# A change to a kernel

A Trainium2 kernel in raw Bass for eight cores. Each change is traced through the code before it is run; then its result is given, and at the end why.

## The inputs

From the reference program:

~~~python
D_MODEL = 1024
BATCH = 4
SEQ = 4096
DEPTH = 1
CTX_LEN = 256
GRID_W = 64
HEAD_DIM = 128
N_HEADS_GDN = 4
N_HEADS_RET = 4
W_GDN = N_HEADS_GDN * HEAD_DIM
W_RET = N_HEADS_RET * HEAD_DIM
MIX_WIDTH = W_GDN + W_RET
IN_COLS = 4 * W_GDN + 4 * N_HEADS_GDN + 4 * W_RET
CONV_K = 5
CHUNK = 64
D_FF = ((8 * D_MODEL + 3 * 256 - 1) // (3 * 256)) * 256
ROPE_THETA = 10000.0
ROPE_SEQ_PAIRS = 16
ROPE_ROW_PAIRS = 24
ROPE_COL_PAIRS = 24
HALF = HEAD_DIM // 2
NORM_EPS = 1e-6
def setup_inputs(seed: int = 0) -> dict:
    key = jax.random.key(seed)
    ks = jax.random.split(key, 19)
    f32 = jnp.float32
    def nrm(k, shape, scale):
        return scale * jax.random.normal(k, shape, f32)
    x = nrm(ks[0], (BATCH, SEQ, D_MODEL), 1.0)
    c = nrm(ks[1], (BATCH, D_MODEL), 1.0)
    ctx = nrm(ks[2], (BATCH, CTX_LEN, D_MODEL), 1.0)
    c_ctx = nrm(ks[3], (D_MODEL,), 1.0)
    ada_w = nrm(ks[4], (DEPTH, D_MODEL, 6 * D_MODEL), D_MODEL ** -0.5)
    ada_b = nrm(ks[5], (DEPTH, 6 * D_MODEL), 0.02)
    norm_mix_g = 1.0 + nrm(ks[6], (DEPTH, D_MODEL), 0.05)
    norm_ffn_g = 1.0 + nrm(ks[7], (DEPTH, D_MODEL), 0.05)
    w_in = nrm(ks[8], (DEPTH, D_MODEL, IN_COLS), D_MODEL ** -0.5)
    conv_w = nrm(ks[9], (DEPTH, CONV_K, 3 * W_GDN), CONV_K ** -0.5)
    gdn_a_log = jnp.log(jax.random.uniform(ks[10], (DEPTH, 2, N_HEADS_GDN), f32, 1.0, 16.0))
    dt = jnp.exp(jax.random.uniform(ks[11], (DEPTH, 2, N_HEADS_GDN), f32, math.log(1e-3), math.log(1e-1)))
    gdn_dt_bias = dt + jnp.log(-jnp.expm1(-dt))
    gdn_norm_g = 1.0 + nrm(ks[12], (DEPTH, HEAD_DIM), 0.05)
    heads = jnp.arange(N_HEADS_RET, dtype=f32)
    ret_decay_logit = jnp.log(2.0 ** (5.0 + heads) - 1.0) + nrm(ks[13], (DEPTH, 2, N_HEADS_RET), 0.01)
    ret_norm_g = 1.0 + nrm(ks[14], (DEPTH, HEAD_DIM), 0.05)
    w_out = nrm(ks[15], (DEPTH, MIX_WIDTH, D_MODEL), MIX_WIDTH ** -0.5)
    w_ffn_in = nrm(ks[16], (DEPTH, D_MODEL, 2 * D_FF), D_MODEL ** -0.5)
    w_ffn_out = nrm(ks[17], (DEPTH, D_FF, D_MODEL), D_FF ** -0.5)
    final_g = 1.0 + nrm(ks[18], (D_MODEL,), 0.05)
    return {"x": x, "c": c, "ctx": ctx, "c_ctx": c_ctx, "ada_w": ada_w, "ada_b": ada_b,
            "norm_mix_g": norm_mix_g, "norm_ffn_g": norm_ffn_g, "w_in": w_in, "conv_w": conv_w,
            "gdn_a_log": gdn_a_log, "gdn_dt_bias": gdn_dt_bias, "gdn_norm_g": gdn_norm_g,
            "ret_decay_logit": ret_decay_logit, "ret_norm_g": ret_norm_g, "w_out": w_out,
            "w_ffn_in": w_ffn_in, "w_ffn_out": w_ffn_out, "final_g": final_g}
~~~

## The kernel

This version passes the check below. Parts that the changes do not touch are left out, as marked.

~~~python
import contextlib
import numpy as np
import concourse.bass as bass
import concourse.mybir as mybir
from concourse.bass_utils import run_bass_kernel_spmd
F32 = mybir.dt.float32
BF16 = mybir.dt.bfloat16
U8 = mybir.dt.uint8
AF = mybir.ActivationFunctionType
ALU = mybir.AluOpType
CTX, LAT, DM, HD, C = 256, 4096, 1024, 128, 128
T = CTX + LAT
NCH = T // C
OWN0, OWN1 = 2, 18
NOWN = 16
DFF = 2816
EPS = 1e-6
QS = float(HD) ** -0.5
CB_I, CB_MI, CB_MS, CB_LM, CB_DIST, CB_ONES, NCB = 0, 1, 3, 5, 19, 21, 22
RO_GN, RO_RN, RO_AL, RO_DTB, RO_RL, NRS = 0, 128, 256, 264, 272, 280
RO_FG, RO_B1, RO_B2, NRO = 280, 1304, 2328, 3352
class Signal:
    counting = True
    def __init__(self, sem):
        self.sem = sem
        self.n = 0
        self.value = {}
    def up(self, *keys, by=1):
        self.n += by
        if Signal.counting:
            for k in keys:
                self.value[k] = self.n
        return self.sem, by
    def dma(self, *keys):
        return self.up(*keys, by=16)
    def at(self, *key):
        k = key[0] if len(key) == 1 else key
        if Signal.counting:
            return self.sem, 1
        return self.sem, self.value[k]
class Nothing:
    def then_inc(self, sem, by):
        return self
class Engine:
    def __init__(self, real):
        self.real = real
        self.had = {}
    def wait_ge(self, sem, value):
        if self.real is None or self.had.get(sem.num, 0) >= value:
            return
        self.had[sem.num] = value
        self.real.wait_ge(sem, value)
    def matmul(self, out, lhsT, rhs, start=True, stop=True):
        return self.real.matmul(out, lhsT, rhs, start=start, stop=stop) if self.real else Nothing()
    def transpose(self, out, in_, ident):
        return self.real.transpose(out, in_, ident) if self.real else Nothing()
    def activation(self, out, in_, func, **kw):
        return self.real.activation(out, in_, func, **kw) if self.real else Nothing()
    def copy(self, out, in_):
        return self.real.copy(out, in_) if self.real else Nothing()
    def tensor_copy(self, out, in_):
        return self.real.tensor_copy(out, in_) if self.real else Nothing()
    def tensor_tensor(self, out, a, b, op):
        return self.real.tensor_tensor(out, a, b, op) if self.real else Nothing()
    def tensor_scalar(self, out, a, s1, s2, op0, op1=None):
        if not self.real:
            return Nothing()
        if op1 is None:
            return self.real.tensor_scalar(out, a, s1, None, op0)
        return self.real.tensor_scalar(out, a, s1, s2, op0, op1)
    def scalar_tensor_tensor(self, out, a, s, b, op0, op1):
        return self.real.scalar_tensor_tensor(out, a, s, b, op0, op1) if self.real else Nothing()
    def copy_predicated(self, out, mask, data):
        return self.real.copy_predicated(out, mask, data) if self.real else Nothing()
    def memset(self, out, v):
        return self.real.memset(out, v) if self.real else Nothing()
    def dma_start(self, out, in_):
        return self.real.dma_start(out=out, in_=in_) if self.real else Nothing()
    def drain(self):
        return self.real.drain() if self.real else Nothing()
def interleave(gens):
    gens = list(gens)
    while gens:
        nxt = []
        for g in gens:
            try:
                yield next(g)
                nxt.append(g)
            except StopIteration:
                pass
        gens = nxt
def chain(gs):
    for g in gs:
        yield from g
def delayed(g, n):
    for _ in range(n):
        yield None
    yield from g
def prep_steps(g):
    for k in ("kp", "dec", "nA", "init"):
        yield (k, g, 0)
    for l in range(2, 8):
        yield ("X", g, l)
        yield ("ED", g, l)
def scan_steps(g, j):
    yield ("pk", g, j)
    yield ("pv", g, j)
    if g["full"]:
        yield ("pq", g, j)
    yield ("S", g, j)
def gdn_groups():
    fg = [(0, c0, [0, 1]) for c0 in [0] + list(range(OWN0, OWN1, 2))]
    rg = [(1, c0, [1, 0]) for c0 in [0] + list(range(NCH - 2, OWN0 - 1, -2))]
    out = []
    i = k = 0
    while i < len(fg) or k < len(rg):
        if k < len(rg):
            out.append(rg[k]); k += 1
        if i < len(fg) and k * len(fg) >= i * len(rg):
            out.append(fg[i]); i += 1
    last = {}
    groups = []
    for n, (d, c0, order) in enumerate(out):
        groups.append(dict(n=n, d=d, c0=c0, order=order, t=n % 4, s=n % 8, full=OWN0 <= c0 < OWN1))
    for g in groups:
        g["before"] = []
        for j in g["order"]:
            g["before"].append(last.get(g["d"]))
            last[g["d"]] = g["c0"] + j
    return groups
def gdn_schedule(groups):
    out = []
    prev = []
    for w0 in range(0, len(groups) + 4, 4):
        wave = groups[w0:w0 + 4]
        gens = [delayed(prep_steps(g), i) for i, g in enumerate(wave)]
        for d in range(2):
            sc = [scan_steps(g, j) for g in prev if g["d"] == d for j in range(2)]
            if sc:
                gens.append(chain(sc))
        out += [s for s in interleave(gens) if s is not None]
        prev = wave
    return out
def ret_schedule():
    def step(d, c):
        if OWN0 <= c < OWN1:
            yield ("qk", d, c)
        yield ("S", d, c)
    def batch():
        yield ("kz", 1, 0)
        yield ("batch", 1, 0)
# ... lines 152 to 154 left out
def build():
    nc = bass.Bass("TRN2", target_bir_lowering=False)
    def IN(name, shape):
        return nc.dram_tensor(name, list(shape), F32, kind="ExternalInput").ap()
# ... lines 159 to 164 left out
    out = nc.dram_tensor("out", [2048, DM], F32, kind="ExternalOutput").ap()
    adv = ada_w.rearrange("(k p) n -> p k n", p=128)
    wv = w_in.rearrange("(k p) n -> p k n", p=128)
    wov = w_out.rearrange("(k p) n -> p k n", p=128)
    wfov = w_fo.rearrange("(k p) n -> p k n", p=128)
    wfiv = w_fi.rearrange("(k p) n -> p k n", p=128)
    top = contextlib.ExitStack()
    def sig(name):
        return Signal(top.enter_context(nc.semaphore(name)))
    def SB(stack, name, shape, dt):
        return stack.enter_context(nc.sbuf_tensor(name, list(shape), dt))
    with top:
        banks = [top.enter_context(nc.psum_tensor("bank%d" % i, [128, 512], F32)) for i in range(8)]
        def bank16(i):
            return banks[i][:, :].bitcast(BF16)
# ... lines 180 to 184 left out
        idb = SB(top, "idb", [128, 128], BF16)
        def cb(i):
            i = i - 14 if i >= CB_DIST else i
            return cstf[:, i * 128:(i + 1) * 128]
        ones_f = cb(CB_ONES)
        MI = [cb(CB_MI), cb(CB_MI + 1)]; MS = [cb(CB_MS), cb(CB_MS + 1)]; DIST = [cb(CB_DIST), cb(CB_DIST + 1)]
        def LM8(d, l):
            return lm8[:, d * 7 + (l - 1), :, :]
        modT = SB(top, "modT", [128, 48, 2], F32)
        g1row = SB(top, "g1row", [128, DM], BF16); g2row = SB(top, "g2row", [128, DM], BF16)
        sc1 = SB(top, "sc1", [128, 8, 4], F32)
        sc2 = SB(top, "sc2", [128, 8, 2], F32)
# ... lines 197 to 206 left out
        yT = SB(top, "yT", [128, 8, 2048], BF16)
# ... lines 208 to 235 left out
        W_ = 256
        def bfv(base, k):
            return base[:, k * W_:(k + 1) * W_].rearrange("p (g x) -> p g x", x=128)
        def f32v(base, k):
            return base[:, k * W_:(k + 2) * W_].bitcast(F32).rearrange("p (g x) -> p g x", x=128)
# ... lines 241 to 267 left out
        wo = SB(top, "wo", [128, 8, DM], BF16)
        fgrow = SB(top, "fgrow", [128, DM], F32)
        wfo = SB(top, "wfo", [128, 22, DM], BF16)
        wst = [SB(top, "wst%d" % i, [128, 8, 512], BF16) for i in range(2)]
        x1 = SB(top, "x1", [128, 4, DM], F32)
        h2T = SB(top, "h2T", [128, 8, 512], BF16)
        aT = SB(top, "aT", [128, 22, 512], BF16)
        xob = [SB(top, "xob%d" % i, [128, DM], F32) for i in range(2)]
        fsq = [SB(top, "fsq%d" % i, [128, DM], BF16) for i in range(2)]
        fss = [SB(top, "fss%d" % i, [128, 4], F32) for i in range(2)]
        fxn = [SB(top, "fxn%d" % i, [128, DM], BF16) for i in range(2)]
        sg = [SB(top, "sg%d" % i, [128, 4, 512], BF16) for i in range(2)]
        ob = [SB(top, "ob%d" % i, [128, DM], F32) for i in range(2)]
        d_cst = sig("d_cst"); d_lmf = sig("d_lmf"); const = sig("const"); stage = sig("stage")
        d_cv = sig("d_cv"); d_bias = sig("d_bias"); d_adw = [sig("d_adw%d" % i) for i in range(2)]
        scv_ok = sig("scv_ok"); scb_ok = sig("scb_ok"); ada = sig("ada"); grow = sig("grow"); mod = sig("mod")
        d_xt = [sig("d_xt%d" % i) for i in range(2)]
# ... lines 285 to 298 left out
        d_row = sig("d_row"); d_ob = [sig("d_ob%d" % i) for i in range(2)]; wo_dve = sig("wo_dve"); wo_pool = sig("wo_pool")
        d_xo = [sig("d_xo%d" % i) for i in range(2)]; x1p = sig("x1p"); x1_ok = sig("x1_ok"); f_rstd = sig("f_rstd"); f_xn = sig("f_xn")
        f_tr = sig("f_tr"); f_ha = sig("f_ha"); f_hd = sig("f_hd"); d_wst = [sig("d_wst%d" % i) for i in range(2)]
        ffp = sig("ffp"); f_sg = sig("f_sg"); f_aT = sig("f_aT"); wfo_ok = sig("wfo_ok"); fop = sig("fop"); x2 = sig("x2")
        o_rstd = sig("o_rstd"); o_ok = sig("o_ok"); d_out = [sig("d_out%d" % i) for i in range(2)]
# ... lines 304 to 310 left out
        def bc(ap2d, n=2):
            return ap2d.unsqueeze(1).to_broadcast([128, n, 128])
        def fl(ap):
            return ap.rearrange("p g x -> p (g x)")
        def end_of(e, k):
            e.drain().then_inc(*stage.up((k, e.real is None)))
            e.wait_ge(stage.sem, 4 * k)
        def sp_program(sp):
# ... lines 319 to 338 left out
            sp.wait_ge(stage.sem, 4 * 3)
            sp.dma_start(fgrow[:], rowc[:, RO_FG:RO_FG + DM]).then_inc(*d_row.dma("fg"))
            for k in range(8):
                if k >= 2:
                    sp.wait_ge(*(wo_dve if k % 2 else wo_pool).at(k - 2))
                sp.dma_start(ob[k % 2][:], wov[:, k, :]).then_inc(*d_ob[k % 2].dma(("wo", k)))
            for grp in range(4):
                for bb in range(4):
                    blk = grp * 4 + bb
                    if blk >= 2:
                        sp.wait_ge(*x1_ok.at(blk - 2, 1))
                    sp.dma_start(xob[blk % 2][:], xo[blk * 128:(blk + 1) * 128, :]).then_inc(*d_xo[blk % 2].dma(blk))
                if grp == 0:
                    for j in range(22):
                        if j >= 2:
                            sp.wait_ge(*wfo_ok.at(j - 2))
                        else:
                            sp.wait_ge(*(wo_dve if j else wo_pool).at(6 + j))
                        sp.dma_start(ob[j % 2][:], wfov[:, j, :]).then_inc(*d_ob[j % 2].dma(("wfo", j)))
                for bb in range(4):
                    blk = grp * 4 + bb
                    sp.wait_ge(*o_ok.at(blk))
                    sp.dma_start(out[blk * 128:(blk + 1) * 128, :], ob[blk % 2][:]).then_inc(*d_out[blk % 2].dma(blk))
            sp.wait_ge(*d_out[0].at(14))
            sp.wait_ge(*d_out[1].at(15))
        def pe_program(pe):
            pe.wait_ge(*scv_ok.at("scv"))
# ... lines 366 to 535 left out
        def pe_ret(pe, h):
# ... lines 537 to 609 left out
            for oc in own:
                pe.wait_ge(*on_pool.at(h, oc))
                if oc >= 2:
                    pe.wait_ge(*y_ok.at(h, oc - 2))
                pe.transpose(bank16(6 + oc % 2)[:, 0:128], ysc[oc % 2][:], idb[:]).then_inc(*on_pe.up((h, oc)))
            pe.wait_ge(*y_ok.at(h, 15))
        def pe_ffn(pe):
            pe.wait_ge(*wo_dve.at(7))
            pe.wait_ge(*wo_pool.at(6))
            nst = 0
            for grp in range(4):
                for bb in range(4):
                    blk = grp * 4 + bb
                    for hf in range(2):
                        if blk >= 1:
                            pe.wait_ge(*x1_ok.at(blk - 1, hf))
                        if grp >= 1:
                            pe.wait_ge(*x2.at(blk - 1 if bb == 0 else grp * 4 - 1, 1))
                        for k in range(8):
                            m = pe.matmul(banks[hf][:, :], yT[:, k, blk * 128:(blk + 1) * 128], wo[:, k, hf * 512:(hf + 1) * 512], k == 0, k == 7)
                        m.then_inc(*x1p.up((blk, hf)))
                    pe.wait_ge(*f_xn.at(blk))
                    if blk >= 1:
                        pe.wait_ge(*f_ha.at(blk - 1))
                        pe.wait_ge(*f_hd.at(blk - 1))
                    for k in range(8):
                        m = pe.transpose(bank16(2 + k // 4)[:, (k % 4) * 128:(k % 4 + 1) * 128], fxn[blk % 2][:, k * 128:(k + 1) * 128], idb[:])
                    m.then_inc(*f_tr.up(blk))
                pe.wait_ge(*f_ha.at(grp * 4 + 3))
                pe.wait_ge(*f_hd.at(grp * 4 + 3))
                for j0 in range(0, 22, 4):
                    nj = min(4, 22 - j0)
                    pe.wait_ge(*d_wst[nst % 2].at(nst))
                    for jj in range(nj):
                        j = j0 + jj
                        if j >= 2:
                            pe.wait_ge(*f_sg.at(grp, j - 2))
                        elif grp >= 1:
                            pe.wait_ge(*f_sg.at(grp - 1, 20 + j))
                        for k in range(8):
                            m = pe.matmul(banks[4 + j % 2][:, :], wst[nst % 2][:, k, jj * 128:(jj + 1) * 128], h2T[:, k, :], k == 0, k == 7)
                        m.then_inc(*ffp.up((grp, "g", j), ("wst", nst)))
                    nst += 1
                    pe.wait_ge(*d_wst[nst % 2].at(nst))
                    for jj in range(nj):
                        j = j0 + jj
                        if j >= 2:
                            pe.wait_ge(*f_aT.at(grp, j - 2))
                        elif grp >= 1:
                            pe.wait_ge(*f_aT.at(grp - 1, 20 + j))
                        for k in range(8):
                            m = pe.matmul(banks[6 + j % 2][:, :], wst[nst % 2][:, k, jj * 128:(jj + 1) * 128], h2T[:, k, :], k == 0, k == 7)
                        m.then_inc(*ffp.up((grp, "u", j), ("wst", nst)))
                    nst += 1
                pe.wait_ge(*f_aT.at(grp, 21))
                pe.wait_ge(*wfo_ok.at(21))
                for bb in range(4):
                    blk = grp * 4 + bb
                    for hf in range(2):
                        if bb >= 1:
                            pe.wait_ge(*x2.at(blk - 1, hf))
                        for j in range(22):
                            m = pe.matmul(banks[hf][:, :], aT[:, j, bb * 128:(bb + 1) * 128], wfo[:, j, hf * 512:(hf + 1) * 512], j == 0, j == 21)
                        m.then_inc(*fop.up((blk, hf)))
        def act_program(act):
            act.wait_ge(*d_cv.at("cv"))
# ... lines 676 to 807 left out
        def act_ret(act, h):
# ... lines 809 to 863 left out
            for oc in own:
                act.wait_ge(*on_pe.at(h, oc))
                act.copy(yT[:, h, oc * 128:(oc + 1) * 128], bank16(6 + oc % 2)[:, 0:128]).then_inc(*y_ok.up((h, oc)))
        def act_ffn(act):
            for grp in range(4):
                for bb in range(4):
                    blk = grp * 4 + bb
                    i = blk % 2
                    act.wait_ge(*x1_ok.at(blk, 1))
                    if blk >= 2:
                        act.wait_ge(*f_xn.at(blk - 2))
                    if grp >= 1:
                        act.wait_ge(*o_ok.at(grp * 4 - 1))
                    act.activation(fsq[i][:], x1[:, bb, :], AF.Square, accum_out=fss[i][:, 0:1]).then_inc(*f_rstd.up(("sq", blk)))
                    act.wait_ge(*f_rstd.at("sq", blk))
                    act.activation(fss[i][:, 1:2], fss[i][:, 0:1], AF.Ln, bias=EPS, scale=1.0 / DM).then_inc(*f_rstd.up(("ln", blk)))
                    act.wait_ge(*f_rstd.at("ln", blk))
                    act.activation(fss[i][:, 2:3], fss[i][:, 1:2], AF.Exp, scale=-0.5).then_inc(*f_rstd.up(("rs", blk)))
                    act.wait_ge(*f_tr.at(blk))
                    for k in range(4):
                        m = act.activation(h2T[:, k, bb * 128:(bb + 1) * 128], bank16(2)[:, k * 128:(k + 1) * 128], AF.Identity,
                                           bias=sc2[:, k, 1:2], scale=sc2[:, k, 0:1])
                    m.then_inc(*f_ha.up(blk))
                for j in range(22):
                    act.wait_ge(*ffp.at(grp, "g", j))
                    if j >= 8:
                        act.wait_ge(*f_aT.at(grp, j - 8))
                    act.activation(sg[(j // 4) % 2][:, j % 4, :], banks[4 + j % 2][:, :], AF.Silu).then_inc(*f_sg.up((grp, j)))
                for bb in range(4):
                    blk = grp * 4 + bb
                    i = blk % 2
                    act.wait_ge(*x2.at(blk, 1))
                    if blk >= 2:
                        act.wait_ge(*o_ok.at(blk - 2))
                    act.activation(fsq[i][:], x1[:, bb, :], AF.Square, accum_out=fss[i][:, 0:1]).then_inc(*o_rstd.up(("sq", blk)))
                    act.wait_ge(*o_rstd.at("sq", blk))
                    act.activation(fss[i][:, 1:2], fss[i][:, 0:1], AF.Ln, bias=EPS, scale=1.0 / DM).then_inc(*o_rstd.up(("ln", blk)))
                    act.wait_ge(*o_rstd.at("ln", blk))
                    act.activation(fss[i][:, 2:3], fss[i][:, 1:2], AF.Exp, scale=-0.5).then_inc(*o_rstd.up(("rs", blk)))
        def dve_program(dve):
# ... lines 904 to 907 left out
            dve.tensor_copy(idb[:], cstf[:, 0:128]).then_inc(*const.up("idb"))
# ... lines 909 to 923 left out
            dve.tensor_copy(sc2[:, :, 1], modT[:, 24:32, 0]).then_inc(*mod.up("sc2"))
# ... lines 925 to 1058 left out
        def dve_rope(dve, i, bank, c0, G):
            pv3 = bank[:, 0:G * 128].rearrange("p (g x) -> p g x", x=128)
            t1 = pv3[:, :, 0:64]; t2 = pv3[:, :, 64:128]
            cosv = cs_sb[:, c0:c0 + G, 0:64]; sinv = cs_sb[:, c0:c0 + G, 64:128]
            dve.tensor_tensor(rts[i][:, 0, 0:G, :], t1, cosv, ALU.mult)
            dve.tensor_tensor(rts[i][:, 1, 0:G, :], t2, sinv, ALU.mult)
            dve.tensor_tensor(rts[i][:, 2, 0:G, :], t1, sinv, ALU.mult)
            return dve.tensor_tensor(rts[i][:, 3, 0:G, :], t2, cosv, ALU.mult)
# ... lines 1067 to 1134 left out
        def dve_ffn(dve):
            for k in range(1, 8, 2):
                dve.wait_ge(*d_ob[1].at("wo", k))
                dve.tensor_tensor(wo[:, k, :], ob[1][:], g1row[:], ALU.mult).then_inc(*wo_dve.up(k))
            for grp in range(4):
                for bb in range(4):
                    blk = grp * 4 + bb
                    i = blk % 2
                    dve.wait_ge(*d_xo[i].at(blk))
                    if grp >= 1:
                        dve.wait_ge(*o_ok.at(grp * 4 - 1))
                    for hf in range(2):
                        dve.wait_ge(*x1p.at(blk, hf))
                        dve.tensor_tensor(x1[:, bb, hf * 512:(hf + 1) * 512], banks[hf][:, :], xob[i][:, hf * 512:(hf + 1) * 512], ALU.add).then_inc(*x1_ok.up((blk, hf)))
                    dve.wait_ge(*f_rstd.at("rs", blk))
                    if blk >= 2:
                        dve.wait_ge(*f_tr.at(blk - 2))
                    dve.tensor_scalar(fxn[i][:], x1[:, bb, :], fss[i][:, 2:3], None, ALU.mult).then_inc(*f_xn.up(blk))
                    dve.wait_ge(*f_tr.at(blk))
                    for k in range(4, 8):
                        m = dve.tensor_scalar(h2T[:, k, bb * 128:(bb + 1) * 128], bank16(3)[:, (k - 4) * 128:(k - 3) * 128],
                                              sc2[:, k, 0:1], sc2[:, k, 1:2], ALU.mult, ALU.add)
                    m.then_inc(*f_hd.up(blk))
                for j in range(22):
                    dve.wait_ge(*ffp.at(grp, "u", j))
                    dve.wait_ge(*f_sg.at(grp, j))
                    if grp >= 1:
                        dve.wait_ge(*fop.at(grp * 4 - 1, 1))
                    dve.tensor_tensor(aT[:, j, :], banks[6 + j % 2][:, :], sg[(j // 4) % 2][:, j % 4, :], ALU.mult).then_inc(*f_aT.up((grp, j)))
                    if grp == 0:
                        dve.wait_ge(*d_ob[j % 2].at("wfo", j))
                        dve.tensor_tensor(wfo[:, j, :], ob[j % 2][:], g2row[:], ALU.mult).then_inc(*wfo_ok.up(j))
                for bb in range(4):
                    blk = grp * 4 + bb
                    i = blk % 2
                    for hf in range(2):
                        dve.wait_ge(*fop.at(blk, hf))
                        dve.wait_ge(*f_xn.at(grp * 4 + 3))
                        dve.tensor_tensor(x1[:, bb, hf * 512:(hf + 1) * 512], banks[hf][:, :], x1[:, bb, hf * 512:(hf + 1) * 512], ALU.add).then_inc(*x2.up((blk, hf)))
                    dve.wait_ge(*o_rstd.at("rs", blk))
                    if blk >= 2:
                        dve.wait_ge(*d_out[i].at(blk - 2))
                    else:
                        dve.wait_ge(*wfo_ok.at(21))
                    dve.wait_ge(*d_row.at("fg"))
                    dve.scalar_tensor_tensor(ob[i][:], x1[:, bb, :], fss[i][:, 2:3], fgrow[:], ALU.mult, ALU.mult).then_inc(*o_ok.up(blk))
        def pool_program(pool):
            end_of(pool, 1)
            pool.dma_start(wab[:], w_ab.rearrange("(k p) n -> p k n", p=128)).then_inc(*d_wab.dma("wab"))
            for h in range(4):
                for w, col in (("k", 512 + h * 128), ("v", 1024 + h * 128), ("q", h * 128), ("z", 1536 + h * 128)):
                    if w == "k" and h > 0:
                        pool.wait_ge(*zp.at(h - 1, 15))
                    elif w == "v":
                        pool.wait_ge(*proj.at(h, "k", 8))
                    elif w == "q":
                        pool.wait_ge(*proj.at(h, "v", 8))
                    elif w == "z":
                        pool.wait_ge(*proj.at(h, "q", 4))
                    pool.dma_start(wq[:], wv[:, :, col:col + 128]).then_inc(*d_wq.dma((h, w)))
                pool.wait_ge(*q_ok.at(h))
                if h > 0:
                    pool.wait_ge(*y_ok.at(h - 1, 15))
                for d in range(2):
                    pool.memset(Sf[d][:], 0.0)
                    pool.memset(Sb[d][:], 0.0)
                pool.memset(oacc[:], 0.0).then_inc(*zero.up(h))
                pool.wait_ge(*zero.at(h))
                pool_waves(pool, h)
                for oc in own:
                    pool.wait_ge(*on_dve.at(h, oc))
                    if oc >= 2:
                        pool.wait_ge(*on_pe.at(h, oc - 2))
                    else:
                        pool.wait_ge(*z_ok.at(h, 15))
                    pool.tensor_tensor(ysc[oc % 2][:], junk[:, 128 + (oc % 2) * 128:256 + (oc % 2) * 128], zs[:, oc, :], ALU.mult).then_inc(*on_pool.up((h, oc)))
            end_of(pool, 2)
            for c0, G in kgroups:
                m = pool.dma_start(cs_sb[:, c0:c0 + G, :], cs[:, c0:c0 + G, :])
                m.then_inc(*d_cs.dma("all"))
            for h in range(4, 8):
                pool_ret(pool, h)
            end_of(pool, 3)
            pool_ffn(pool)
# ... lines 1219 to 1251 left out
        def pool_first(h, c):
            return order_of[c] == 0
# ... lines 1254 to 1307 left out
        def pool_ffn(pool):
            for k in range(0, 8, 2):
                pool.wait_ge(*d_ob[0].at("wo", k))
                pool.tensor_tensor(wo[:, k, :], ob[0][:], g1row[:], ALU.mult).then_inc(*wo_pool.up(k))
            nst = 0
            for grp in range(4):
                for j0 in range(0, 22, 4):
                    nj = min(4, 22 - j0)
                    for half in range(2):
                        if nst >= 2:
                            pool.wait_ge(*ffp.at("wst", nst - 2))
                        pool.dma_start(wst[nst % 2][:, :, 0:nj * 128], wfiv[:, :, half * DFF + j0 * 128:half * DFF + (j0 + nj) * 128]).then_inc(*d_wst[nst % 2].dma(nst))
                        nst += 1
        programs = dict(sync=sp_program, tensor=pe_program, scalar=act_program, vector=dve_program, gpsimd=pool_program)
        signals = [s for s in locals().values() if isinstance(s, Signal)]
        signals += [s for ring in (d_adw, d_xt, d_rw, d_ob, d_xo, d_wst, d_out) for s in ring]
# ... lines 1324 to 1336 left out
def _flipseq(a):
    return np.concatenate([a[:CTX][::-1], a[CTX:][::-1]], axis=0)
def _rope_tables():
    rows = LAT // 64
    row = np.repeat(np.arange(rows, dtype=np.float32), 64)
    col = np.tile(np.arange(64, dtype=np.float32), rows)
# ... lines 1343 to 1345 left out
    def aa(pos, n):
        inv = (np.float32(10000.0) ** (-np.arange(n, dtype=np.float32) / np.float32(n))).astype(np.float32)
        return pos[:, None] * inv[None, :]
# ... lines 1349 to 1450 left out
~~~

## The check

Each version is built for the chip and then run in the instruction-level simulator with its race detector on. The run must end, and the outputs must be finite and agree with the reference within bounds. A version can fail by a data race, a semaphore race, a deadlock, NaN or inf, wrong values, a read of memory that it has not written, or a refusal by the build. The simulator fills memory that was never written with NaN and refuses most reads of bytes that still belong to an earlier tile.

## Change 1, to the kernel above

~~~diff
--- before.py
+++ after.py
@@ -268,16 +268,16 @@
         wo = SB(top, "wo", [128, 8, DM], BF16)
         fgrow = SB(top, "fgrow", [128, DM], F32)
         wfo = SB(top, "wfo", [128, 22, DM], BF16)
-        wst = [SB(top, "wst%d" % i, [128, 8, 512], BF16) for i in range(2)]
-        x1 = SB(top, "x1", [128, 4, DM], F32)
-        h2T = SB(top, "h2T", [128, 8, 512], BF16)
+        wst = [SB(top, "wst%d" % i, [128, 8, 2, 256], BF16) for i in range(3)]
+        x1 = [SB(top, "x1%d" % i, [128, 4, DM], F32) for i in range(2)]
         aT = SB(top, "aT", [128, 22, 512], BF16)
-        xob = [SB(top, "xob%d" % i, [128, DM], F32) for i in range(2)]
-        fsq = [SB(top, "fsq%d" % i, [128, DM], BF16) for i in range(2)]
-        fss = [SB(top, "fss%d" % i, [128, 4], F32) for i in range(2)]
+        fsq = SB(top, "fsq", [128, DM], BF16)
+        fss = [SB(top, "fss%d" % i, [128, 4], F32) for i in range(2)]; oss2 = [SB(top, "oss2%d" % i, [128, 4], F32) for i in range(2)]
         fxn = [SB(top, "fxn%d" % i, [128, DM], BF16) for i in range(2)]
-        sg = [SB(top, "sg%d" % i, [128, 4, 512], BF16) for i in range(2)]
+        sg = [SB(top, "sg%d" % i, [128, 512], BF16) for i in range(3)]
         ob = [SB(top, "ob%d" % i, [128, DM], F32) for i in range(2)]
+        wstage = [x1[1][:, i, :] for i in range(3)]
+        wstage += [aT[:, 4 * i:4 * i + 4, :].rearrange("p a x -> p (a x)").bitcast(F32) for i in range(5)]
         d_cst = sig("d_cst"); d_lmf = sig("d_lmf"); const = sig("const"); stage = sig("stage")
         d_cv = sig("d_cv"); d_bias = sig("d_bias"); d_adw = [sig("d_adw%d" % i) for i in range(2)]
         scv_ok = sig("scv_ok"); scb_ok = sig("scb_ok"); ada = sig("ada"); grow = sig("grow"); mod = sig("mod")
@@ -296,10 +296,10 @@
         r_k = sig("r_k"); r_v = sig("r_v"); r_q = sig("r_q"); r_z = sig("r_z"); r_rot = sig("r_rot"); r_kt = sig("r_kt"); r_qt = sig("r_qt")
         r_ktp = sig("r_ktp"); r_qtp = sig("r_qtp"); r_kT = sig("r_kT"); r_vt = sig("r_vt"); r_qT = sig("r_qT"); r_zs = sig("r_zs")
         rc_act = sig("rc_act"); rc_dve = sig("rc_dve"); kz = sig("kz"); kzp = sig("kzp")
-        d_row = sig("d_row"); d_ob = [sig("d_ob%d" % i) for i in range(2)]; wo_dve = sig("wo_dve"); wo_pool = sig("wo_pool")
-        d_xo = [sig("d_xo%d" % i) for i in range(2)]; x1p = sig("x1p"); x1_ok = sig("x1_ok"); f_rstd = sig("f_rstd"); f_xn = sig("f_xn")
-        f_tr = sig("f_tr"); f_ha = sig("f_ha"); f_hd = sig("f_hd"); d_wst = [sig("d_wst%d" % i) for i in range(2)]
-        ffp = sig("ffp"); f_sg = sig("f_sg"); f_aT = sig("f_aT"); wfo_ok = sig("wfo_ok"); fop = sig("fop"); x2 = sig("x2")
+        d_row = sig("d_row"); d_wo = [sig("d_wo%d" % i) for i in range(8)]; d_ob = [sig("d_ob%d" % i) for i in range(2)]; wo_dve = sig("wo_dve"); wo_pool = sig("wo_pool")
+        d_x1 = [sig("d_x1%d" % i) for i in range(8)]; x1p = sig("x1p"); x1_ok = sig("x1_ok"); f_rstd = sig("f_rstd"); f_xn = sig("f_xn")
+        f_tr = sig("f_tr"); f_ha = sig("f_ha"); f_hd = sig("f_hd"); d_wst = [sig("d_wst%d" % i) for i in range(3)]
+        ffg = sig("ffg"); ffu = sig("ffu"); f_sg = sig("f_sg"); f_aT = sig("f_aT"); wfo_ok = sig("wfo_ok"); fop = sig("fop"); x2 = sig("x2")
         o_rstd = sig("o_rstd"); o_ok = sig("o_ok"); d_out = [sig("d_out%d" % i) for i in range(2)]
         groups = gdn_groups()
         waves = gdn_schedule(groups)
@@ -339,26 +339,23 @@
             sp.wait_ge(stage.sem, 4 * 3)
             sp.dma_start(fgrow[:], rowc[:, RO_FG:RO_FG + DM]).then_inc(*d_row.dma("fg"))
             for k in range(8):
-                if k >= 2:
-                    sp.wait_ge(*(wo_dve if k % 2 else wo_pool).at(k - 2))
-                sp.dma_start(ob[k % 2][:], wov[:, k, :]).then_inc(*d_ob[k % 2].dma(("wo", k)))
-            for grp in range(4):
-                for bb in range(4):
-                    blk = grp * 4 + bb
-                    if blk >= 2:
-                        sp.wait_ge(*x1_ok.at(blk - 2, 1))
-                    sp.dma_start(xob[blk % 2][:], xo[blk * 128:(blk + 1) * 128, :]).then_inc(*d_xo[blk % 2].dma(blk))
-                if grp == 0:
-                    for j in range(22):
-                        if j >= 2:
-                            sp.wait_ge(*wfo_ok.at(j - 2))
-                        else:
-                            sp.wait_ge(*(wo_dve if j else wo_pool).at(6 + j))
-                        sp.dma_start(ob[j % 2][:], wfov[:, j, :]).then_inc(*d_ob[j % 2].dma(("wfo", j)))
-                for bb in range(4):
-                    blk = grp * 4 + bb
-                    sp.wait_ge(*o_ok.at(blk))
-                    sp.dma_start(out[blk * 128:(blk + 1) * 128, :], ob[blk % 2][:]).then_inc(*d_out[blk % 2].dma(blk))
+                sp.dma_start(wstage[k], wov[:, k, :]).then_inc(*d_wo[k].dma(k))
+            for bb in range(4):
+                sp.dma_start(x1[0][:, bb, :], xo[bb * 128:(bb + 1) * 128, :]).then_inc(*d_x1[bb].dma(bb))
+            for j in range(2):
+                sp.dma_start(ob[j][:], wfov[:, j, :]).then_inc(*d_ob[j].dma(("wfo", j)))
+            sp.wait_ge(*wo_dve.at("staged"))
+            sp.wait_ge(*wo_pool.at("staged"))
+            for bb in range(4):
+                sp.dma_start(x1[1][:, bb, :], xo[(4 + bb) * 128:(5 + bb) * 128, :]).then_inc(*d_x1[4 + bb].dma(4 + bb))
+            for j in range(2, 22):
+                sp.wait_ge(*wfo_ok.at(j - 2))
+                sp.dma_start(ob[j % 2][:], wfov[:, j, :]).then_inc(*d_ob[j % 2].dma(("wfo", j)))
+            for blk in range(16):
+                sp.wait_ge(*o_ok.at(blk))
+                sp.dma_start(out[blk * 128:(blk + 1) * 128, :], ob[blk % 2][:]).then_inc(*d_out[blk % 2].dma(blk))
+                if blk < 8:
+                    sp.dma_start(x1[blk // 4][:, blk % 4, :], xo[(blk + 8) * 128:(blk + 9) * 128, :]).then_inc(*d_x1[blk % 8].dma(blk + 8))
             sp.wait_ge(*d_out[0].at(14))
             sp.wait_ge(*d_out[1].at(15))
         def pe_program(pe):
@@ -613,62 +610,68 @@
                     pe.wait_ge(*y_ok.at(h, oc - 2))
                 pe.transpose(bank16(6 + oc % 2)[:, 0:128], ysc[oc % 2][:], idb[:]).then_inc(*on_pe.up((h, oc)))
             pe.wait_ge(*y_ok.at(h, 15))
+        def pe_outproj(pe, blk):
+            for hf in range(2):
+                if blk >= 1:
+                    pe.wait_ge(*x1_ok.at(blk - 1, hf))
+                if 4 <= blk and blk % 4 == 0 and blk >= 8:
+                    pe.wait_ge(*x2.at(blk - 5, hf))
+                for k in range(8):
+                    m = pe.matmul(banks[hf][:, :], yT[:, k, blk * 128:(blk + 1) * 128], wo[:, k, hf * 512:(hf + 1) * 512], k == 0, k == 7)
+                m.then_inc(*x1p.up((blk, hf)))
+        def pe_normT(pe, blk):
+            pe.wait_ge(*f_xn.at(blk))
+            if blk >= 1:
+                pe.wait_ge(*f_ha.at(blk - 1))
+                pe.wait_ge(*f_hd.at(blk - 1))
+            for k in range(8):
+                m = pe.transpose(bank16(2 + k // 4)[:, (k % 4) * 128:(k % 4 + 1) * 128], fxn[blk % 2][:, k * 128:(k + 1) * 128], idb[:])
+            m.then_inc(*f_tr.up(blk))
         def pe_ffn(pe):
-            pe.wait_ge(*wo_dve.at(7))
-            pe.wait_ge(*wo_pool.at(6))
-            nst = 0
+            pe.wait_ge(*wo_dve.at("staged"))
+            pe.wait_ge(*wo_pool.at("staged"))
+            for bb in range(4):
+                pe_outproj(pe, bb)
+                if bb:
+                    pe_normT(pe, bb - 1)
+            pe_normT(pe, 3)
             for grp in range(4):
-                for bb in range(4):
-                    blk = grp * 4 + bb
-                    for hf in range(2):
-                        if blk >= 1:
-                            pe.wait_ge(*x1_ok.at(blk - 1, hf))
-                        if grp >= 1:
-                            pe.wait_ge(*x2.at(blk - 1 if bb == 0 else grp * 4 - 1, 1))
-                        for k in range(8):
-                            m = pe.matmul(banks[hf][:, :], yT[:, k, blk * 128:(blk + 1) * 128], wo[:, k, hf * 512:(hf + 1) * 512], k == 0, k == 7)
-                        m.then_inc(*x1p.up((blk, hf)))
-                    pe.wait_ge(*f_xn.at(blk))
-                    if blk >= 1:
-                        pe.wait_ge(*f_ha.at(blk - 1))
-                        pe.wait_ge(*f_hd.at(blk - 1))
-                    for k in range(8):
-                        m = pe.transpose(bank16(2 + k // 4)[:, (k % 4) * 128:(k % 4 + 1) * 128], fxn[blk % 2][:, k * 128:(k + 1) * 128], idb[:])
-                    m.then_inc(*f_tr.up(blk))
                 pe.wait_ge(*f_ha.at(grp * 4 + 3))
                 pe.wait_ge(*f_hd.at(grp * 4 + 3))
-                for j0 in range(0, 22, 4):
-                    nj = min(4, 22 - j0)
-                    pe.wait_ge(*d_wst[nst % 2].at(nst))
-                    for jj in range(nj):
-                        j = j0 + jj
-                        if j >= 2:
-                            pe.wait_ge(*f_sg.at(grp, j - 2))
-                        elif grp >= 1:
-                            pe.wait_ge(*f_sg.at(grp - 1, 20 + j))
-                        for k in range(8):
-                            m = pe.matmul(banks[4 + j % 2][:, :], wst[nst % 2][:, k, jj * 128:(jj + 1) * 128], h2T[:, k, :], k == 0, k == 7)
-                        m.then_inc(*ffp.up((grp, "g", j), ("wst", nst)))
-                    nst += 1
-                    pe.wait_ge(*d_wst[nst % 2].at(nst))
-                    for jj in range(nj):
-                        j = j0 + jj
-                        if j >= 2:
-                            pe.wait_ge(*f_aT.at(grp, j - 2))
-                        elif grp >= 1:
-                            pe.wait_ge(*f_aT.at(grp - 1, 20 + j))
-                        for k in range(8):
-                            m = pe.matmul(banks[6 + j % 2][:, :], wst[nst % 2][:, k, jj * 128:(jj + 1) * 128], h2T[:, k, :], k == 0, k == 7)
-                        m.then_inc(*ffp.up((grp, "u", j), ("wst", nst)))
-                    nst += 1
-                pe.wait_ge(*f_aT.at(grp, 21))
-                pe.wait_ge(*wfo_ok.at(21))
+                for j in range(22):
+                    t = grp * 11 + j // 2
+                    if j % 2 == 0:
+                        pe.wait_ge(*d_wst[t % 3].at(t))
+                    if j >= 2:
+                        pe.wait_ge(*f_sg.at(grp, j - 2))
+                    elif grp >= 1:
+                        pe.wait_ge(*f_sg.at(grp - 1, 20 + j))
+                    for k in range(8):
+                        m = pe.matmul(banks[4 + j % 2][:, :], wst[t % 3][:, k, 0, (j % 2) * 128:(j % 2 + 1) * 128], yT[:, k, grp * 512:(grp + 1) * 512], k == 0, k == 7)
+                    m.then_inc(*ffg.up((grp, j)))
+                    if j >= 2:
+                        pe.wait_ge(*f_aT.at(grp, j - 2))
+                    elif grp >= 1:
+                        pe.wait_ge(*f_aT.at(grp - 1, 20 + j))
+                    for k in range(8):
+                        m = pe.matmul(banks[6 + j % 2][:, :], wst[t % 3][:, k, 1, (j % 2) * 128:(j % 2 + 1) * 128], yT[:, k, grp * 512:(grp + 1) * 512], k == 0, k == 7)
+                    m.then_inc(*ffu.up((grp, j), ("wst", t)))
+                    if grp < 3 and j in (2, 6, 10, 14):
+                        pe_outproj(pe, grp * 4 + 4 + (j - 2) // 4)
+                    if grp < 3 and j in (6, 10, 14, 18):
+                        pe_normT(pe, grp * 4 + 4 + (j - 6) // 4)
+                if grp < 3:
+                    pe.wait_ge(*x1_ok.at(grp * 4 + 7, 1))
                 for bb in range(4):
                     blk = grp * 4 + bb
                     for hf in range(2):
                         if bb >= 1:
                             pe.wait_ge(*x2.at(blk - 1, hf))
                         for j in range(22):
+                            if blk == 0:
+                                pe.wait_ge(*wfo_ok.at(j))
+                            if bb == 0:
+                                pe.wait_ge(*f_aT.at(grp, j))
                             m = pe.matmul(banks[hf][:, :], aT[:, j, bb * 128:(bb + 1) * 128], wfo[:, j, hf * 512:(hf + 1) * 512], j == 0, j == 21)
                         m.then_inc(*fop.up((blk, hf)))
         def act_program(act):
@@ -864,42 +867,52 @@
             for oc in own:
                 act.wait_ge(*on_pe.at(h, oc))
                 act.copy(yT[:, h, oc * 128:(oc + 1) * 128], bank16(6 + oc % 2)[:, 0:128]).then_inc(*y_ok.up((h, oc)))
+        def act_norm(act, blk):
+            i = blk % 2
+            act.wait_ge(*x1_ok.at(blk, 1))
+            if blk >= 2:
+                act.wait_ge(*f_xn.at(blk - 2))
+            act.activation(fsq[:], x1[blk // 4 % 2][:, blk % 4, :], AF.Square, accum_out=fss[i][:, 0:1]).then_inc(*f_rstd.up(("sq", blk)))
+            act.wait_ge(*f_rstd.at("sq", blk))
+            act.activation(fss[i][:, 1:2], fss[i][:, 0:1], AF.Ln, bias=EPS, scale=1.0 / DM).then_inc(*f_rstd.up(("ln", blk)))
+            act.wait_ge(*f_rstd.at("ln", blk))
+            act.activation(fss[i][:, 2:3], fss[i][:, 1:2], AF.Exp, scale=-0.5).then_inc(*f_rstd.up(("rs", blk)))
+        def act_h2T(act, blk):
+            act.wait_ge(*f_tr.at(blk))
+            for k in range(4):
+                m = act.activation(yT[:, k, blk * 128:(blk + 1) * 128], bank16(2)[:, k * 128:(k + 1) * 128], AF.Identity,
+                                   bias=sc2[:, k, 1:2], scale=sc2[:, k, 0:1])
+            m.then_inc(*f_ha.up(blk))
         def act_ffn(act):
+            for bb in range(4):
+                act_norm(act, bb)
+                act_h2T(act, bb)
             for grp in range(4):
-                for bb in range(4):
-                    blk = grp * 4 + bb
-                    i = blk % 2
-                    act.wait_ge(*x1_ok.at(blk, 1))
-                    if blk >= 2:
-                        act.wait_ge(*f_xn.at(blk - 2))
-                    if grp >= 1:
-                        act.wait_ge(*o_ok.at(grp * 4 - 1))
-                    act.activation(fsq[i][:], x1[:, bb, :], AF.Square, accum_out=fss[i][:, 0:1]).then_inc(*f_rstd.up(("sq", blk)))
-                    act.wait_ge(*f_rstd.at("sq", blk))
-                    act.activation(fss[i][:, 1:2], fss[i][:, 0:1], AF.Ln, bias=EPS, scale=1.0 / DM).then_inc(*f_rstd.up(("ln", blk)))
-                    act.wait_ge(*f_rstd.at("ln", blk))
-                    act.activation(fss[i][:, 2:3], fss[i][:, 1:2], AF.Exp, scale=-0.5).then_inc(*f_rstd.up(("rs", blk)))
-                    act.wait_ge(*f_tr.at(blk))
-                    for k in range(4):
-                        m = act.activation(h2T[:, k, bb * 128:(bb + 1) * 128], bank16(2)[:, k * 128:(k + 1) * 128], AF.Identity,
-                                           bias=sc2[:, k, 1:2], scale=sc2[:, k, 0:1])
-                    m.then_inc(*f_ha.up(blk))
                 for j in range(22):
-                    act.wait_ge(*ffp.at(grp, "g", j))
-                    if j >= 8:
-                        act.wait_ge(*f_aT.at(grp, j - 8))
-                    act.activation(sg[(j // 4) % 2][:, j % 4, :], banks[4 + j % 2][:, :], AF.Silu).then_inc(*f_sg.up((grp, j)))
+                    act.wait_ge(*ffg.at(grp, j))
+                    if j >= 3:
+                        act.wait_ge(*f_aT.at(grp, j - 3))
+                    elif grp:
+                        act.wait_ge(*f_aT.at(grp - 1, 21))
+                    act.activation(sg[j % 3][:], banks[4 + j % 2][:, :], AF.Silu).then_inc(*f_sg.up((grp, j)))
+                    if grp < 3 and j in (4, 8, 12, 16):
+                        act_norm(act, grp * 4 + 4 + (j - 4) // 4)
+                    if grp < 3 and j in (7, 11, 15, 19):
+                        act_h2T(act, grp * 4 + 4 + (j - 7) // 4)
                 for bb in range(4):
                     blk = grp * 4 + bb
                     i = blk % 2
                     act.wait_ge(*x2.at(blk, 1))
                     if blk >= 2:
                         act.wait_ge(*o_ok.at(blk - 2))
-                    act.activation(fsq[i][:], x1[:, bb, :], AF.Square, accum_out=fss[i][:, 0:1]).then_inc(*o_rstd.up(("sq", blk)))
+                    act.wait_ge(*f_rstd.at("sq", min(grp * 4 + 7, 15)))
+                    if bb:
+                        act.wait_ge(*o_rstd.at("sq", blk - 1))
+                    act.activation(fsq[:], x1[grp % 2][:, bb, :], AF.Square, accum_out=oss2[i][:, 0:1]).then_inc(*o_rstd.up(("sq", blk)))
                     act.wait_ge(*o_rstd.at("sq", blk))
-                    act.activation(fss[i][:, 1:2], fss[i][:, 0:1], AF.Ln, bias=EPS, scale=1.0 / DM).then_inc(*o_rstd.up(("ln", blk)))
+                    act.activation(oss2[i][:, 1:2], oss2[i][:, 0:1], AF.Ln, bias=EPS, scale=1.0 / DM).then_inc(*o_rstd.up(("ln", blk)))
                     act.wait_ge(*o_rstd.at("ln", blk))
-                    act.activation(fss[i][:, 2:3], fss[i][:, 1:2], AF.Exp, scale=-0.5).then_inc(*o_rstd.up(("rs", blk)))
+                    act.activation(oss2[i][:, 2:3], oss2[i][:, 1:2], AF.Exp, scale=-0.5).then_inc(*o_rstd.up(("rs", blk)))
         def dve_program(dve):
             dve.wait_ge(*d_lmf.at("lmf"))
             for g in range(2):
@@ -1132,52 +1145,66 @@
                 if oc >= 2:
                     dve.wait_ge(*on_pool.at(h, oc - 2))
                 dve.tensor_scalar(junkE[:, 2 * (oc % 2), :], oacc[:, oc, :], ross[:, 0, oc:oc + 1], ross[:, 3, oc:oc + 1], ALU.subtract, ALU.mult).then_inc(*on_dve.up((h, oc)))
+        def dve_x1(dve, blk):
+            x = x1[blk // 4 % 2]
+            dve.wait_ge(*d_x1[blk % 8].at(blk))
+            for hf in range(2):
+                dve.wait_ge(*x1p.at(blk, hf))
+                dve.tensor_tensor(x[:, blk % 4, hf * 512:(hf + 1) * 512], banks[hf][:, :], x[:, blk % 4, hf * 512:(hf + 1) * 512], ALU.add).then_inc(*x1_ok.up((blk, hf)))
+        def dve_xn(dve, blk):
+            i = blk % 2
+            dve.wait_ge(*f_rstd.at("rs", blk))
+            if blk >= 2:
+                dve.wait_ge(*f_tr.at(blk - 2))
+            dve.tensor_scalar(fxn[i][:], x1[blk // 4 % 2][:, blk % 4, :], fss[i][:, 2:3], None, ALU.mult).then_inc(*f_xn.up(blk))
+        def dve_h2T(dve, blk):
+            dve.wait_ge(*f_tr.at(blk))
+            for k in range(4, 8):
+                m = dve.tensor_scalar(yT[:, k, blk * 128:(blk + 1) * 128], bank16(3)[:, (k - 4) * 128:(k - 3) * 128],
+                                      sc2[:, k, 0:1], sc2[:, k, 1:2], ALU.mult, ALU.add)
+            m.then_inc(*f_hd.up(blk))
         def dve_ffn(dve):
-            for k in range(1, 8, 2):
-                dve.wait_ge(*d_ob[1].at("wo", k))
-                dve.tensor_tensor(wo[:, k, :], ob[1][:], g1row[:], ALU.mult).then_inc(*wo_dve.up(k))
+            for k in (1, 3, 4, 5, 6, 7):
+                dve.wait_ge(*d_wo[k].at(k))
+                m = dve.tensor_tensor(wo[:, k, :], wstage[k], g1row[:], ALU.mult)
+            m.then_inc(*wo_dve.up("staged"))
+            for bb in range(4):
+                dve_x1(dve, bb)
+                dve_xn(dve, bb)
+                dve_h2T(dve, bb)
             for grp in range(4):
-                for bb in range(4):
-                    blk = grp * 4 + bb
-                    i = blk % 2
-                    dve.wait_ge(*d_xo[i].at(blk))
-                    if grp >= 1:
-                        dve.wait_ge(*o_ok.at(grp * 4 - 1))
-                    for hf in range(2):
-                        dve.wait_ge(*x1p.at(blk, hf))
-                        dve.tensor_tensor(x1[:, bb, hf * 512:(hf + 1) * 512], banks[hf][:, :], xob[i][:, hf * 512:(hf + 1) * 512], ALU.add).then_inc(*x1_ok.up((blk, hf)))
-                    dve.wait_ge(*f_rstd.at("rs", blk))
-                    if blk >= 2:
-                        dve.wait_ge(*f_tr.at(blk - 2))
-                    dve.tensor_scalar(fxn[i][:], x1[:, bb, :], fss[i][:, 2:3], None, ALU.mult).then_inc(*f_xn.up(blk))
-                    dve.wait_ge(*f_tr.at(blk))
-                    for k in range(4, 8):
-                        m = dve.tensor_scalar(h2T[:, k, bb * 128:(bb + 1) * 128], bank16(3)[:, (k - 4) * 128:(k - 3) * 128],
-                                              sc2[:, k, 0:1], sc2[:, k, 1:2], ALU.mult, ALU.add)
-                    m.then_inc(*f_hd.up(blk))
                 for j in range(22):
-                    dve.wait_ge(*ffp.at(grp, "u", j))
+                    dve.wait_ge(*ffu.at(grp, j))
                     dve.wait_ge(*f_sg.at(grp, j))
                     if grp >= 1:
                         dve.wait_ge(*fop.at(grp * 4 - 1, 1))
-                    dve.tensor_tensor(aT[:, j, :], banks[6 + j % 2][:, :], sg[(j // 4) % 2][:, j % 4, :], ALU.mult).then_inc(*f_aT.up((grp, j)))
+                    else:
+                        dve.wait_ge(*wo_dve.at("staged"))
+                        dve.wait_ge(*wo_pool.at("staged"))
+                    dve.tensor_tensor(aT[:, j, :], banks[6 + j % 2][:, :], sg[j % 3][:], ALU.mult).then_inc(*f_aT.up((grp, j)))
                     if grp == 0:
                         dve.wait_ge(*d_ob[j % 2].at("wfo", j))
                         dve.tensor_tensor(wfo[:, j, :], ob[j % 2][:], g2row[:], ALU.mult).then_inc(*wfo_ok.up(j))
+                    if grp < 3 and j in (3, 7, 11, 15):
+                        dve_x1(dve, grp * 4 + 4 + (j - 3) // 4)
+                    if grp < 3 and j in (5, 9, 13, 17):
+                        dve_xn(dve, grp * 4 + 4 + (j - 5) // 4)
+                    if grp < 3 and j in (7, 11, 15, 19):
+                        dve_h2T(dve, grp * 4 + 4 + (j - 7) // 4)
                 for bb in range(4):
                     blk = grp * 4 + bb
                     i = blk % 2
                     for hf in range(2):
                         dve.wait_ge(*fop.at(blk, hf))
                         dve.wait_ge(*f_xn.at(grp * 4 + 3))
-                        dve.tensor_tensor(x1[:, bb, hf * 512:(hf + 1) * 512], banks[hf][:, :], x1[:, bb, hf * 512:(hf + 1) * 512], ALU.add).then_inc(*x2.up((blk, hf)))
+                        dve.tensor_tensor(x1[grp % 2][:, bb, hf * 512:(hf + 1) * 512], banks[hf][:, :], x1[grp % 2][:, bb, hf * 512:(hf + 1) * 512], ALU.add).then_inc(*x2.up((blk, hf)))
                     dve.wait_ge(*o_rstd.at("rs", blk))
                     if blk >= 2:
                         dve.wait_ge(*d_out[i].at(blk - 2))
                     else:
                         dve.wait_ge(*wfo_ok.at(21))
                     dve.wait_ge(*d_row.at("fg"))
-                    dve.scalar_tensor_tensor(ob[i][:], x1[:, bb, :], fss[i][:, 2:3], fgrow[:], ALU.mult, ALU.mult).then_inc(*o_ok.up(blk))
+                    dve.scalar_tensor_tensor(ob[i][:], x1[grp % 2][:, bb, :], oss2[i][:, 2:3], fgrow[:], ALU.mult, ALU.mult).then_inc(*o_ok.up(blk))
         def pool_program(pool):
             end_of(pool, 1)
             pool.dma_start(wab[:], w_ab.rearrange("(k p) n -> p k n", p=128)).then_inc(*d_wab.dma("wab"))
@@ -1306,21 +1333,20 @@
                 pool.wait_ge(*on_pool.at(h, "g", oc))
                 pool.tensor_tensor(ysc[i][:], junkE[:, 2 * i + 1, :], zs[:, oc, :], ALU.mult).then_inc(*on_pool.up((h, oc)))
         def pool_ffn(pool):
-            for k in range(0, 8, 2):
-                pool.wait_ge(*d_ob[0].at("wo", k))
-                pool.tensor_tensor(wo[:, k, :], ob[0][:], g1row[:], ALU.mult).then_inc(*wo_pool.up(k))
-            nst = 0
-            for grp in range(4):
-                for j0 in range(0, 22, 4):
-                    nj = min(4, 22 - j0)
-                    for half in range(2):
-                        if nst >= 2:
-                            pool.wait_ge(*ffp.at("wst", nst - 2))
-                        pool.dma_start(wst[nst % 2][:, :, 0:nj * 128], wfiv[:, :, half * DFF + j0 * 128:half * DFF + (j0 + nj) * 128]).then_inc(*d_wst[nst % 2].dma(nst))
-                        nst += 1
+            for t in range(44):
+                if t >= 3:
+                    pool.wait_ge(*ffu.at("wst", t - 3))
+                for half in range(2):
+                    c = half * DFF + (t % 11) * 256
+                    pool.dma_start(wst[t % 3][:, :, half, :], wfiv[:, :, c:c + 256]).then_inc(*d_wst[t % 3].dma(t))
+                if t == 2:
+                    for k in (0, 2):
+                        pool.wait_ge(*d_wo[k].at(k))
+                        m = pool.tensor_tensor(wo[:, k, :], wstage[k], g1row[:], ALU.mult)
+                    m.then_inc(*wo_pool.up("staged"))
         programs = dict(sync=sp_program, tensor=pe_program, scalar=act_program, vector=dve_program, gpsimd=pool_program)
         signals = [s for s in locals().values() if isinstance(s, Signal)]
-        signals += [s for ring in (d_adw, d_xt, d_rw, d_ob, d_xo, d_wst, d_out) for s in ring]
+        signals += [s for ring in (d_adw, d_xt, d_rw, d_ob, d_x1, d_wst, d_out, d_wo) for s in ring]
         Signal.counting = True
         for p in programs.values():
             p(Engine(None))
~~~

### Trace

1. The hunks, in order.
- Allocations: `wst` becomes three `[128, 8, 2, 256]` slots and `x1` two `[128, 4, DM]` buffers. `h2T` and `xob` go, `fsq` becomes single, `sg` becomes three `[128, 512]`, and `oss2` is new. `wstage` aliases `x1[1]` rows 0-2 and `aT` rows 0-19.
- Semaphores: `d_wo` x8 and `d_x1` x8 replace `d_xo`. `d_wst` grows to three. `ffp` splits into `ffg` and `ffu`.
- SP: all `wo` rows load at once, `xo` loads straight into `x1`, and blocks 8-15 reload it.
- PE: `pe_outproj` (banks 0, 1) and `pe_normT` (banks 2, 3) move inside the gate/up loop (banks 4-7). The normalised input is read from `yT`.
- ACT and DVE: matching helpers at fixed j; `oss2` for the final norm.
- Pool: 44 pairs of weight DMAs, with `wo` rows 0 and 2 scaled after t = 2. The signal list gains `d_wo` and `d_x1`.

2. Does it fit? Bytes per partition removed: wst 16384, x1 16384, h2T 8192, xob 8192, fsq 4096, sg 8192, together 61440. Added: 24576 + 32768 + 2048 + 3072 + 32 (`oss2`) = 62496. Growth is 1056. The printed residents (the FFN list 162880 with fss and oss2, yT 32768, g1row and g2row 4096, small ones 832, cstf about 4096) come to about 204672. The Trainium skill puts the usable size at about 208 KiB, or 212992. Other allocations are left out, so no total can be formed; nothing printed exceeds the limit.

3. `wstage` shapes: `aT[:, 4*i:4*i+4, :]` is 4 x 512 bf16, or 1024 F32; i = 4 ends at row 19 of 22. DVE takes k = 1, 3..7 and Pool 0, 2, so all eight `wo` rows are written. PE waits for both "staged" values.
Are the aliases overwritten early? SP loads `x1[1]` only after `wo_dve.at("staged")` and `wo_pool.at("staged")`. DVE writes `aT[:, 0]` in grp 0 after the same two waits. Each increment sits on the last instruction of its series; DVE's queue is strict FIFO, and each Q7 core does its share in order with completion needing all cores. Closed.

4. Weight ring. For t = 0, two DMAs raise `d_wst[0]` to 32, and `at(0)` is 32, the full sum. For t = 3, Pool waits `ffu.at("wst", 0)`; that key is written at j = 0 and again at j = 1, so the second value stands. PE had already waited for 32 before those matmuls, so t = 3 cannot help meet that wait; the next is 64. The last, t = 43, is grp 3 with t % 11 = 10, columns 2560-2815, exactly DFF. The halves go to `[:, :, 0, :]` and `[:, :, 1, :]`, disjoint bytes although interleaved. The DMA casts F32 to BF16 and is issued from Pool, as the skill requires.

5. Can writing the normalised input into `yT` destroy output-projection input? Block 4: `pe_outproj(4)` reads columns 512-639 and raises x1p. DVE adds and raises x1_ok(4,1). ACT computes the statistic, DVE raises f_xn(4), PE transposes and raises f_tr(4), and only then do ACT (k 0-3) and DVE (k 4-7) write those columns. Other blocks use other columns. Gate matmuls of grp 1 wait `f_ha.at(7)` and `f_hd.at(7)`. Ordered.

6. Banks 0 and 1, where the old `x2` waits were removed.
- Block 4 follows only block 3 there: `x1_ok.at(3, hf)`.
- Block 8 follows the grp 0 down-projection: `x2.at(3, hf)`. Block 12 waits x2(7, hf).
- Down-projection block 0 follows outproj(7): `x1_ok.at(7, 1)`, which covers hf 0 by count.
- Group 3 has neither wait for block 12. Bank hf was last read by DVE for x2(11, hf). DVE issues `f_aT(3, 0)` after those reads, its queue is FIFO, and PE waits f_aT(3, j) before that matmul. So it is ordered.
Banks 2 and 3 keep `f_ha`/`f_hd` at blk-1. Banks 4-7 keep the j-2 waits.

7. Does the interleaving deadlock? Group 0:
- PE j = 2, then outproj(4), needing x1_ok(3). DVE after j = 3 does x1(4).
- ACT after j = 4 does norm(4), needing x1_ok(4,1). DVE j = 5 needs f_sg(5), issued after that norm; no dependence runs back.
- DVE xn(4) after j = 5. PE j = 6 needs f_sg(4) and f_aT(4), then outproj(5) with x1_ok(4), then normT(4) with f_xn(4). DVE needs only ffu(5) for that, issued already.
- DVE j = 7 needs ffu(7), after normT(4). Then x1(5), with x1p(5) raised after PE j = 6, and h2T(4). ACT h2T(4) follows its j = 7.
- Middle: ACT j = 8 then norm(5), DVE j = 9 then xn(5), PE j = 10 then outproj(6) and normT(5), needing f_ha(4) and f_hd(4) from j = 7.
- Last: outproj(7) at j = 14, x1 at 15, norm at 16, xn at 17, normT at 18, h2T at 19. It advances.
The opening four blocks: PE outproj(1) needs x1_ok(0), normT(0) needs f_xn(0); DVE then gets f_tr(0) and proceeds to x1(1). Fine.

8. `x1` reuse. SP reloads block 8 into `x1[0]` row 0 after `o_ok.at(0)`. That DVE instruction follows o_rstd rs(0), hence ACT's Square read. The add waits `d_x1[0].at(8)` = 32, after 16 was consumed. `8 // 4 % 2` is 0, the same buffer. Block 15 uses `x1[1]` row 3, loaded after o_ok(7). Closed.

9. Small buffers.
- `sg[j % 3]`: ACT waits f_aT(grp, j-3), or f_aT(grp-1, 21) for j < 3.
- `fss`: f_xn(blk-2). `oss2`: o_ok(blk-2). `fxn`: f_tr(blk-2).
- Single `fsq`: is there a write after write on ACT? Each Square is followed on ACT by a wait for its own "sq" increment before anything else, so the next is ordered.
- `ob`: wfo DMA j waits wfo_ok(j-2). The output write waits wfo_ok(21) for blocks 0 and 1, then d_out(blk-2). SP finishes the wfo loads before its output loop; they need only group 0's DVE steps.

10. Down-projection: for bb = 0 PE waits f_aT(grp, j) for each j, and for block 0 also wfo_ok(j). Blocks 1-3 come later on PE. Rewriting `aT` waits `fop.at(grp * 4 - 1, 1)`. The x2 add writes `x1` after f_xn, which follows ACT's statistic. Values match the earlier arithmetic; `x` plus projection is still F32.

11. Left out: whether `pe_ffn`, `act_ffn` and `dve_ffn` start behind the stage 3 barrier, and the remaining allocations. The printed SP and Pool lines do start there.

12. Weighing: no unordered access, cycle or illegal operand was found. The riskiest new access is the overwriting of `yT`, closed by `f_tr.at(blk)` standing behind x1p(blk, 1); next is group 3's missing bank wait, closed by f_aT(3, j) through DVE order. What remains is the unsummable space with 1056 more bytes, and anything in the unseen lines. The forecast is a pass.

Verdict before the run: it passes the check (chance of passing: 80 in 100).

### Result

The version passed the check. It also gave the right result on a Trainium2 chip.

## Why change 1 passed

A near version failed with a semaphore race:

~~~text
SemaphoreRace: DVE (I-33748) waits for semaphore $207 d_x10 >= 16, which can be met by SP (I-148) (incremented it to 16) and also by SP (I-156) (incremented it to 32): on hardware the wait may pass after either.
~~~

From that version to this one:

~~~diff
--- before.py
+++ after.py
@@ -298,5 +298,5 @@
         rc_act = sig("rc_act"); rc_dve = sig("rc_dve"); kz = sig("kz"); kzp = sig("kzp")
         d_row = sig("d_row"); d_wo = [sig("d_wo%d" % i) for i in range(8)]; d_ob = [sig("d_ob%d" % i) for i in range(2)]; wo_dve = sig("wo_dve"); wo_pool = sig("wo_pool")
-        d_x1 = [sig("d_x1%d" % i) for i in range(4)]; x1p = sig("x1p"); x1_ok = sig("x1_ok"); f_rstd = sig("f_rstd"); f_xn = sig("f_xn")
+        d_x1 = [sig("d_x1%d" % i) for i in range(8)]; x1p = sig("x1p"); x1_ok = sig("x1_ok"); f_rstd = sig("f_rstd"); f_xn = sig("f_xn")
         f_tr = sig("f_tr"); f_ha = sig("f_ha"); f_hd = sig("f_hd"); d_wst = [sig("d_wst%d" % i) for i in range(3)]
         ffg = sig("ffg"); ffu = sig("ffu"); f_sg = sig("f_sg"); f_aT = sig("f_aT"); wfo_ok = sig("wfo_ok"); fop = sig("fop"); x2 = sig("x2")
@@ -348,5 +348,5 @@
             sp.wait_ge(*wo_pool.at("staged"))
             for bb in range(4):
-                sp.dma_start(x1[1][:, bb, :], xo[(4 + bb) * 128:(5 + bb) * 128, :]).then_inc(*d_x1[bb].dma(4 + bb))
+                sp.dma_start(x1[1][:, bb, :], xo[(4 + bb) * 128:(5 + bb) * 128, :]).then_inc(*d_x1[4 + bb].dma(4 + bb))
             for j in range(2, 22):
                 sp.wait_ge(*wfo_ok.at(j - 2))
@@ -356,5 +356,5 @@
                 sp.dma_start(out[blk * 128:(blk + 1) * 128, :], ob[blk % 2][:]).then_inc(*d_out[blk % 2].dma(blk))
                 if blk < 8:
-                    sp.dma_start(x1[blk // 4][:, blk % 4, :], xo[(blk + 8) * 128:(blk + 9) * 128, :]).then_inc(*d_x1[blk % 4].dma(blk + 8))
+                    sp.dma_start(x1[blk // 4][:, blk % 4, :], xo[(blk + 8) * 128:(blk + 9) * 128, :]).then_inc(*d_x1[blk % 8].dma(blk + 8))
             sp.wait_ge(*d_out[0].at(14))
             sp.wait_ge(*d_out[1].at(15))
@@ -1148,5 +1148,5 @@
         def dve_x1(dve, blk):
             x = x1[blk // 4 % 2]
-            dve.wait_ge(*d_x1[blk % 4].at(blk))
+            dve.wait_ge(*d_x1[blk % 8].at(blk))
             for hf in range(2):
                 dve.wait_ge(*x1p.at(blk, hf))
~~~

The easiest place to break was the count on which DVE waits for `xo` rows that now load straight into `x1`. A semaphore carries only a total, so a wait for 16 is sound only if every other DMA on that semaphore is issued after the wait has passed or after the increments that it counts have arrived. The message reports a breach of this rule, and the Trainium skill warns likewise about two DMAs in flight sharing one semaphore.

In the near version, blocks 0 and 4 shared `d_x1[0]`. SP issued block 4's load after `wo_dve.at("staged")` and `wo_pool.at("staged")`. DVE raises its "staged" before it reaches `dve_x1(dve, 0)`, so nothing tied the second load to DVE's wait for 16, and SP did not wait for the first load's completion either. The message names I-148 (to 16) and I-156 (to 32). From `x1[0]` row 0, three more rows, two `ob` loads and two waits lead to the `x1[1]` row 0 load, which is eight instructions and fits.

This version uses eight semaphores. Blocks 0 and 8 now share one, and SP issues block 8 only after `sp.wait_ge(*o_ok.at(blk))`. DVE raises `o_ok(0)` long after its wait for 16 in `dve_x1(dve, 0)`, so the wait for 16 can be met only by block 0. The same holds for every pair up to 7 and 15.

The trace in hindsight. The forecast was right. Step 8 decided it: it puts the block 8 load behind `o_ok.at(0)` and says 32 is awaited "after 16 was consumed". It treats this mainly as buffer reuse, does not ask about early loads sharing one semaphore, and step 12 names `yT` and the group 3 bank instead. Step 4 did the matching count for `d_wst`. One sentence of step 7 is too narrow: "DVE needs only ffu(5) for that" leaves out waits on ACT, `f_sg(5)` and rs(4), which are also met, so its conclusion stands. Step 2's recount holds: 61440 removed, 62496 added, growth 1056. Step 2's unformed total and step 11 rested on left-out lines; the pass settles that the build accepts the space and that the simulator found no fault there. The chip run is a separate result, and it was right.

To carry over. When loads are issued ahead into a second buffer, check for each completion semaphore that its next DMA is issued only after the consumer's wait on the previous count has passed or after the previous DMA's completion has been waited for; otherwise let the consumer wait for the full sum of the loads in flight, as for `d_wst`, or give each load in flight its own semaphore.
